# A change to a kernel

A Trainium2 kernel in Tile. Each change is traced through the code before it is run; then its result is given, and at the end why.

## The inputs

From the reference program:

~~~python
D_MODEL = 1024
BATCH = 1
SEQ = 1024
DEPTH = 2
D_INNER = 2 * D_MODEL
D_MLSTM = D_INNER // 2
D_RET = D_INNER - D_MLSTM
N_HEADS_MLSTM = 4
N_HEADS_RET = 4
HD_M = D_MLSTM // N_HEADS_MLSTM
HD_R = D_RET // N_HEADS_RET
CONV_K = 4
CHUNK = 64
EPS = 1e-6
ROPE_BASE = 10000.0
D_IN_PROJ = 5 * D_MLSTM + 2 * N_HEADS_MLSTM + 4 * D_RET
kernel_name = 'hybrid_mlstm_retention_parallel_heads'
_drawn_inputs = setup_inputs
def setup_inputs(seed: int = 0) -> dict:
    key = jax.random.key(seed)
    ks = jax.random.split(key, 16)
    f32 = jnp.float32
    x = jax.random.normal(ks[0], (BATCH, SEQ, D_MODEL), f32)
    c = jax.random.normal(ks[1], (BATCH, D_MODEL), f32)
    offset = jax.random.randint(ks[2], (BATCH, 1), 0, 4096, dtype=jnp.int32)
    positions = offset + jnp.arange(SEQ, dtype=jnp.int32)[None, :]
    w_ada = jax.random.normal(ks[3], (DEPTH, D_MODEL, 3 * D_MODEL), f32) * (0.5 * D_MODEL ** -0.5)
    b_ada = jax.random.normal(ks[4], (DEPTH, 3 * D_MODEL), f32) * 0.02
    norm_g = 1.0 + 0.02 * jax.random.normal(ks[5], (DEPTH, D_MODEL), f32)
    w_in = jax.random.normal(ks[6], (DEPTH, D_MODEL, D_IN_PROJ), f32) * (D_MODEL ** -0.5)
    conv_w = jax.random.normal(ks[7], (DEPTH, CONV_K, 2 * D_MLSTM), f32) * (CONV_K ** -0.5)
    conv_b = jax.random.normal(ks[8], (DEPTH, 2 * D_MLSTM), f32) * 0.02
    b_igate = jax.random.normal(ks[9], (DEPTH, N_HEADS_MLSTM), f32) * 0.1
    b_fgate = (jnp.linspace(3.0, 6.0, N_HEADS_MLSTM, dtype=f32)[None, :]
               + 0.1 * jax.random.normal(ks[10], (DEPTH, N_HEADS_MLSTM), f32))
    gn_m = 1.0 + 0.02 * jax.random.normal(ks[11], (DEPTH, D_MLSTM), f32)
    gn_r = 1.0 + 0.02 * jax.random.normal(ks[12], (DEPTH, D_RET), f32)
    w_out = jax.random.normal(ks[13], (DEPTH, D_INNER, D_MODEL), f32) * (D_INNER ** -0.5)
    final_g = 1.0 + 0.02 * jax.random.normal(ks[14], (D_MODEL,), f32)
    return {'x': x, 'c': c, 'positions': positions, 'w_ada': w_ada, 'b_ada': b_ada,
            'norm_g': norm_g, 'w_in': w_in, 'conv_w': conv_w, 'conv_b': conv_b,
            'b_igate': b_igate, 'b_fgate': b_fgate, 'gn_m': gn_m, 'gn_r': gn_r,
            'w_out': w_out, 'final_g': final_g}
def setup_inputs(seed=0):
    import zlib
    import numpy as np
    out = dict(_drawn_inputs(seed))
    spreads = {}
    factors = {'norm_g': 6.316,
     'conv_b': 64.0,
     'b_igate': 200.0,
     'gn_m': 22.254,
     'gn_r': 8.0,
     'final_g': 24.489}
    for name, (base, spread) in spreads.items():
        noise = np.random.default_rng([zlib.crc32(name.encode()), seed]).standard_normal(out[name].shape)
        drawn = base * np.exp(spread * noise) if base else spread * noise
        out[name] = __import__('jax').numpy.asarray(drawn.astype(out[name].dtype))
    for name, factor in factors.items():
        out[name] = (out[name] * factor).astype(out[name].dtype)
    return out
~~~

## The kernel

This version passes the check below. Parts that the changes do not touch are left out, as marked.

~~~python
import math
from contextlib import ExitStack
import numpy as np
import concourse.bass as bass
import concourse.tile as tile
from concourse import mybir
from concourse.masks import make_identity
from concourse._compat import with_exitstack
F32 = mybir.dt.float32
F32R = mybir.dt.float32r
I32 = mybir.dt.int32
AF = mybir.ActivationFunctionType
# ... lines 13 to 15 left out
P = 128
D = 1024
T = 1024
DEPTH = 2
HD = 256
NH = 4
KT = D // P
HALF = 512
CH = 256
NCH = T // CH
EPS = 1e-6
OFF_MQ, OFF_MK, OFF_MV, OFF_MO, OFF_MZ, OFF_I = 0, 1024, 2048, 3072, 4096, 5120
OFF_RQ, OFF_RK, OFF_RV, OFF_RZ = 5128, 6152, 7176, 8200
MAG_Q = 1.5 * 2.0 ** 17
MAG_I = 1.5 * 2.0 ** 23
BIG = 1e30
GAMMA = [1.0 - 2.0 ** (-5.0 - h) for h in range(NH)]
# ... lines 33 to 42 left out
        for tt in range(2):
# ... lines 44 to 55 left out
def tile_hybrid_trunk(ctx, tc, x, c, positions, w_ada, b_ada, norm_g, w_in, conv_w, conv_b,
                      b_igate, b_fgate, gn_m, gn_r, w_out, final_g, consts, out):
    nc = tc.nc
    V, A, G, PE, Q = nc.vector, nc.scalar, nc.gpsimd, nc.tensor, nc.sync
    x = x[0]
    out = out[0]
    cst = ctx.enter_context(tc.tile_pool(name="cst", bufs=1))
    big = ctx.enter_context(tc.tile_pool(name="big", bufs=60))
    wrk = ctx.enter_context(tc.tile_pool(name="wrk", bufs=2))
    dpool = ctx.enter_context(tc.tile_pool(name="dram", bufs=1, space=DRAM))
    pp = ctx.enter_context(tc.tile_pool(name="pp", bufs=2, space=PSUM))
    pa = ctx.enter_context(tc.tile_pool(name="pa", bufs=4, space=PSUM))
    uid = [0]
# ... lines 69 to 71 left out
    def bt(dt=F32, n=512):
        return big.tile([P, n], dt, tag="b", name=nm("b"))
    def wt(tag, n, bufs, dt=F32):
        return wrk.tile([P, n], dt, tag=tag, bufs=bufs, name=nm(tag))
    def ps_a():
        return pa.tile([P, 512], F32, tag="a", name=nm("pa"))
    def ps_p():
# ... lines 79 to 84 stand in the diff
        PE.matmul(o, lt[1], rt[0], start=False, stop=stop)
    ident = cst.tile([P, P], F32, tag="ident", name="ident")
    make_identity(nc, ident)
    ones = cst.tile([P, P], F32, tag="ones", name="ones")
    V.memset(ones, 1.0)
    mhalf = cst.tile([P, 4], F32, tag="mhalf", name="mhalf")
# ... lines 91 to 98 left out
    ydr = [[[dpool.tile([2, P, HALF], F32, name=f"ydr{l}_{h}_{i}") for i in range(2)] for h in range(8)]
           for l in range(DEPTH)]
    mdr = [dpool.tile([NH, T], F32, name=f"mdr{l}") for l in range(DEPTH)]
    cols, gsh = [], []
    def load_cols(l):
# ... lines 104 to 110 left out
        pt = ps_a()
# ... lines 112 to 120 left out
    for l in range(DEPTH):
        cols.append(load_cols(l))
        gsh.append(cst.tile([P, 2, KT], F32, tag=f"gsh{l}", name=f"gsh{l}"))
# ... lines 124 to 127 left out
    pt = ps_a()
    PE.transpose(pt[:, 0:8], crow[0:8, :], ident[0:8, 0:8])
    cact = cst.tile([P, KT], F32, tag="cact", name="cact")
    cth = cst.tile([P, KT], F32, tag="cth", name="cth")
    A.activation(cth, pt[:, 0:8], AF.Tanh, scale=0.5)
    V.scalar_tensor_tensor(cact, cth, 1.0, pt[:, 0:8], ALU.add, ALU.mult)
    V.tensor_scalar(cact, cact, 0.5, None, ALU.mult)
    def finish_gsh(l, k, psh, psc):
        cl = cols[l][0]
        V.tensor_tensor(gsh[l][:, 1, k:k + 1], psh, cl[:, 104 + k:105 + k], ALU.add)
# ... lines 138 to 155 stand in the diff
        for k in range(KT):
            raw = wt("raw", 512, 3)
            Q.dma_start(raw, w_ada[l, k * P:(k + 1) * P, c0:c0 + 512])
            if k == 0:
                V.tensor_scalar(acc, raw, cact[:, 0:1], None, ALU.mult)
# ... lines 161 to 209 stand in the diff
        for p in range(KT // kk):
            raw = wt("raw", 512, 3)
            Q.dma_start(raw.rearrange("p (a b) -> p a b", a=kk),
                        src[p * kk * P:(p + 1) * kk * P, c0:c0 + n].rearrange("(a p) b -> p a b", p=P))
            wH, wL = wt("wH", 512, 5, F32R), wt("wL", 512, 5, F32R)
            A.copy(wH, raw)
            G.tensor_tensor(wL, raw, f(wH), ALU.subtract)
# ... lines 217 to 229 stand in the diff
        for i in range(2):
            pi = wt("acc", 512, 4, I32)
            Q.dma_start(pi, positions[0:1, i * HALF:(i + 1) * HALF].to_broadcast([P, HALF]))
            ang = wt("th", 512, 4)
            V.tensor_copy(ang, pi)
# ... lines 235 to 237 left out
            a2 = ang
# ... lines 239 to 250 left out
            for which, sh in ((1, 0.0), (0, 0.25)):
                tmp = bt()
                if sh:
                    V.tensor_scalar(turn, turn, sh, None, ALU.add)
                V.tensor_scalar(rnd, turn, MAG_I, -MAG_I, ALU.add, ALU.add)
                V.tensor_tensor(tmp, turn, rnd, ALU.subtract)
# ... lines 257 to 263 stand in the diff
        r3 = raw.rearrange("p (k g) -> p k g", k=KT)
        gH, gL = wt("wgH", KT * 36, 1, F32R), wt("wgL", KT * 36, 1, F32R)
        V.memset(f(gH), 0.0)
        V.memset(f(gL), 0.0)
        gH3 = gH.rearrange("p (k g) -> p k g", k=KT)
        gL3 = gL.rearrange("p (k g) -> p k g", k=KT)
# ... lines 270 to 307 stand in the diff
            V.tensor_tensor_scan(mx[0:4], on4[0:4], uh[0:4], prev.get("mx", 0.0), ALU.mult, ALU.max)
            Q.dma_start(mdr[l][:, half * HALF:(half + 1) * HALF], mx[0:4])
            V.tensor_copy(T4[64:68], mx[0:4])
# ... lines 311 to 316 stand in the diff
            V.tensor_copy(C4[:, half * 4:(half + 1) * 4],
                          pt.rearrange("p (t k h) -> p t k h", t=4, k=4)[:, :, :, 0:4])
        ME = wt("ME", 16, 1)
        M4 = ME.rearrange("p (h j) -> p h j", h=4)
        Q.dma_start(M4, mdr[l].rearrange("h (j c) -> h j c", c=CH)[:, :, CH - 1:CH].rearrange("h j o -> o h j")
                    .to_broadcast([P, 4, 4]))
        eul = wt("eul", 64, 1)
        eul4 = eul.rearrange("p (h t o) -> p h t o", h=4, o=2)
        V.memset(eul, 0.0)
        A.activation(eul4[:, :, :, 0], C4[:, :, 1, :].rearrange("p t h -> p h t"), AF.Exp)
        eH, eL = wt("eH", 64, 1, F32R), wt("eL", 64, 1, F32R)
# ... lines 328 to 330 left out
        em3 = em.rearrange("p (h t) -> p h t", h=4)
# ... lines 332 to 335 left out
        wi = wd[:, 0:24].rearrange("p (h j t) -> p h j t", h=4, j=3)
        we = wd[:, 24:48].rearrange("p (h j t) -> p h j t", h=4, j=3)
        dc = wd[:, 48:56].rearrange("p (h j) -> p h j", h=4)
        for h in range(NH):
            me = M4[:, h, 0:3].unsqueeze(2).to_broadcast([P, 3, 2])
            V.tensor_tensor(wi[:, h], me, C4[:, 2:8, 2, h].rearrange("p (j t) -> p j t", t=2), ALU.subtract)
# ... lines 342 to 372 stand in the diff
                j = half * 2 + jj
                for tt in range(2):
                    o = pt[:, jj * 512 + tt * HD:jj * 512 + (tt + 1) * HD]
# ... lines 376 to 381 stand in the diff
                for tt in range(2):
                    o = pt[:, jj * 512 + tt * HD:jj * 512 + (tt + 1) * HD]
                    if ml:
                        s = gt["eul4"][:, h, 2 * j + tt, 0:1]
                    else:
                        s = kc[:, C_GS + 2 * h + tt:C_GS + 2 * h + tt + 1]
                    A.activation(vH3[:, tt, 0:HD], o, AF.Copy, scale=s)
                    V.scalar_tensor_tensor(vL3[:, tt, 0:HD], o, s, f(vH3[:, tt, 0:HD]), ALU.mult, ALU.subtract)
                if ml:
                    for dst, src in ((vH3, gt["eH"]), (vL3, gt["eL"])):
# ... lines 392 to 398 stand in the diff
    def conv_silu(l, hg, which, m, pt):
        cl = cols[l][0]
        ct = which * 8 + hg * 2 + m
        for half in range(2):
            lo = half * HALF
            acc = wt("acc", 512, 4)
            A.activation(acc, pt[:, lo:lo + HALF], AF.Identity, bias=cl[:, 8 + ct:9 + ct],
                         scale=cl[:, 24 + 48 + ct:25 + 48 + ct])
            for d in range(1, 4):
                wcol = cl[:, 24 + 16 * (3 - d) + ct:25 + 16 * (3 - d) + ct]
                s = d if half == 0 else 0
                V.scalar_tensor_tensor(acc[:, s:], pt[:, lo + s - d:lo + HALF - d], wcol, acc[:, s:], ALU.mult, ALU.add)
            th = wt("th", 512, 4)
            A.activation(th, acc, AF.Tanh, scale=0.5)
# ... lines 413 to 418 stand in the diff
                continue
            if kt[j] is None:
                kH, kL = bt(F32R), bt(F32R)
                kt[j] = (kH.rearrange("p (a b) -> p a b", a=2), kL.rearrange("p (a b) -> p a b", a=2))
            pt = ps_a()
            for tt in range(2):
                PE.transpose(pt[:, tt * P:(tt + 1) * P], src[:, jj * CH + tt * P:jj * CH + (tt + 1) * P], ident)
# ... lines 426 to 432 stand in the diff
            else:
# ... lines 434 to 454 stand in the diff
            s, u = wt("acc", 512, 4), wt("acc", 512, 4)
# ... lines 456 to 462 stand in the diff
            a, b = wt("th", 512, 4), wt("th", 512, 4)
            V.tensor_tensor(a, p1[:, sl], sinT[half], ALU.mult)
            V.tensor_tensor(b, p1[:, sl], cosT[half], ALU.mult)
            V.tensor_tensor(s, s, a, ALU.subtract)
            V.tensor_tensor(u, u, b, ALU.add)
            for m, src in ((0, s), (1, u)):
                t2 = (bt(F32R), bt(F32R))
# ... lines 470 to 514 stand in the diff
                if j > 0:
                    pi = ps_a()
                    for dt in range(2):
                        qq = qT[dt][half]
                        mm3(pi[:, 0:W], (qq[0][:, ts], qq[1][:, ts]), (state[0][:, dt, 0:W], state[1][:, dt, 0:W]),
# ... lines 520 to 547 stand in the diff
                    else:
                        A.copy(nd3[:, tt, 0:W], po[:, 0:W])
# ... lines 550 to 557 stand in the diff
            for tt in range(2):
                V.bn_stats(st6[:, 6 * tt:6 * tt + 6], src[tt])
                V.bn_aggr(mv3[:, tt, :], st6[:, 6 * tt:6 * tt + 6])
            va = wt("va", 2, 2)
            rs = wt("rsd", 2, 2)
            if ml:
# ... lines 564 to 566 left out
                V.tensor_tensor(q, q, gt["em3"][:, h, 2 * j:2 * j + 2], ALU.max)
# ... lines 568 to 570 left out
                V.tensor_scalar(va, va, EPS, None, ALU.add)
                G.tensor_tensor(rs, va, mhalf[:, 0:2], ALU.pow)
                V.tensor_tensor(rs, rs, q, ALU.mult)
            else:
                V.tensor_tensor(va, mv3[:, :, 1], kc[:, C_EPS + 2 * h:C_EPS + 2 * h + 2], ALU.add)
# ... lines 576 to 585 stand in the diff
                    PE.transpose(py[:, ct * CH + tt * P:ct * CH + (tt + 1) * P], n3[:, tt, ct * P:(ct + 1) * P], ident)
            y = wt("th", 512, 4)
# ... lines 588 to 596 stand in the diff
        else:
            banks = [ps_a() for _ in range(4)]
        for k in range(16):
            raw = wt("raw", 512, 3)
            Q.dma_start(raw, w_out[l, k * P:(k + 1) * P, cc * 512:(cc + 1) * 512])
            wH, wL = wt("wH", 512, 5, F32R), wt("wL", 512, 5, F32R)
            split_to((wH, wL), raw)
            if yT[half][k] is None:
                yr = wt("acc", 512, 4)
                Q.dma_start(yr, ydr[l][k // 2][half][k % 2])
                y2 = (bt(F32R), bt(F32R))
                split_to(y2, yr)
                yT[half][k] = y2
            yH, yL = yT[half][k]
# ... lines 611 to 616 stand in the diff
            srcx = x[row * P:(row + 1) * P] if l == 0 else xdr[row]
            Q.dma_start(xr, srcx[:, cc * 512:(cc + 1) * 512])
            tmp = wt("th", 512, 4)
            V.tensor_tensor(tmp, banks[tt], gb[cc], ALU.mult)
            V.tensor_tensor(xr, xr, tmp, ALU.add)
            if l < DEPTH - 1:
                Q.dma_start(xdr[row][:, cc * 512:(cc + 1) * 512], xr)
            A.activation(tmp, xr, AF.Square, accum_out=ss[tt][:, cc:cc + 1])
            xnew[tt][cc] = xr
    def row_rstd(ss, tag):
        s = cst.tile([P, 4], F32, tag=tag, bufs=2, name=nm("s"))
        for tt in range(4):
            V.tensor_tensor(s[:, tt:tt + 1], ss[tt][:, 0:1], ss[tt][:, 1:2], ALU.add)
        rs = cst.tile([P, 4], F32, tag=tag + "r", bufs=2, name=nm("rs"))
# ... lines 631 to 637 stand in the diff
        for tt in range(4):
            row = half * 4 + tt
            for cc in range(2):
                xr = bt()
                Q.dma_start(xr, x[row * P:(row + 1) * P, cc * 512:(cc + 1) * 512])
# ... lines 643 to 680 stand in the diff
            fg = []
            for cc in range(2):
                t = bt()
                Q.dma_start(t, final_g[cc * 512:(cc + 1) * 512].unsqueeze(0).to_broadcast([P, 512]))
                fg.append(t)
        for half in range(2):
# ... lines 687 to 702 stand in the diff
_OUTS = [((1, T, D), 'float32')]
def kernel(**inputs):
    import numpy as _np
    import concourse.bacc as _bacc
# ... lines 707 to 709 left out
    for name in _INS:
        a = _np.ascontiguousarray(inputs[name])
        arrays[f"in_{name}_dram"] = a
        args.append(nc.dram_tensor(f"in_{name}_dram", a.shape, mybir.dt.from_np(a.dtype), kind="ExternalInput").ap())
    a = shape_constants()
    arrays["in_consts_dram"] = a
    args.append(nc.dram_tensor("in_consts_dram", a.shape, mybir.dt.from_np(a.dtype), kind="ExternalInput").ap())
    for i, (shape, dtype) in enumerate(_OUTS):
        dt = mybir.dt.from_np(_np.dtype(dtype))
        args.append(nc.dram_tensor(f"out_{i}_dram", shape, dt, kind="ExternalOutput").ap())
# ... lines 720 to 724 left out
~~~

## The check

Each version is built for the chip and then run in the instruction-level simulator with its race detector on. The run must end, and the outputs must be finite and agree with the reference within bounds. A version can fail by a data race, a semaphore race, a deadlock, NaN or inf, wrong values, a read of memory that it has not written, or a refusal by the build. The simulator fills memory that was never written with NaN and refuses most reads of bytes that still belong to an earlier tile. Tile gives a tile its slot at its first write; tiles of one tag take their slots in the order in which the code first writes them, while other ready work may be reordered; a deadlock over slots is found when the kernel is built. The race detector takes semaphore waits and drains, with what follows from them, as order. Queue order serves between TensorE's matmuls and transposes, except in the row-tile case below; on another engine it does not order a compute instruction's write after an earlier compute instruction's read, whatever the distance. It also counts as data races, when nothing orders them, two engines on one PSUM bank and 32-partition quadrant, reads included; two matmuls from different row tiles of one tiling mode into one bank and quadrant; and two Pool instructions in which different Q7 cores both read or both write the same 16 partitions, the cores being counted from each operand's start partition. A wait on an engine's compute instruction covers its earlier compute instructions. Most reads of SBUF or PSUM bytes last written under another tensor's name are refused, padding included.

## Change 1, to the kernel above

~~~diff
--- before.py
+++ after.py
@@ -79,6 +79,28 @@
         return pp.tile([P, 1024], F32, tag="p", name=nm("pp"))
     def f(ap):
         return ap.bitcast(F32)
+    clock = [0]
+    pending = []
+    def launch(gen, delay=0):
+        uid[0] += 1
+        pending.append([clock[0] + delay, uid[0], gen])
+    def tick():
+        clock[0] += 1
+        while True:
+            due = [p for p in pending if p[0] <= clock[0]]
+            if not due:
+                return
+            p = min(due, key=lambda q: (q[0], q[1]))
+            try:
+                p[0] = clock[0] + next(p[2])
+            except StopIteration:
+                pending.remove(p)
+    def drain():
+        while pending:
+            tick()
+    def run_units(gen):
+        for _ in gen:
+            tick()
     def mm3(o, lt, rt, start, stop):
         PE.matmul(o, lt[0], rt[0], start=start, stop=False)
         PE.matmul(o, lt[0], rt[1], start=False, stop=False)
@@ -138,18 +160,27 @@
         t1 = wt("sm1", 1, 2)
         V.scalar_tensor_tensor(t1, psc, 1.0, cl[:, 112 + k:113 + k], ALU.add, ALU.add)
         V.tensor_tensor(gsh[l][:, 0, k:k + 1], t1, cl[:, k:k + 1], ALU.mult)
-    def ada_columns_pe(l, k):
+    def ada_columns_first(l, k):
+        acc = wt("acc", 512, 4)
+        a2 = acc[:, 0:2 * P]
+        a3 = a2.rearrange("p (w b) -> p w b", w=2)
+        for part in range(4):
+            raw = bt()
+            r4 = raw.rearrange("p (a w b) -> p a w b", a=2, w=2)
+            for which in range(2):
+                Q.dma_start(r4[:, :, which, :], w_ada[l, part * 256:(part + 1) * 256,
+                                                      which * D + k * P:which * D + (k + 1) * P]
+                            .rearrange("(a p) b -> p a b", p=P))
+            for a in range(2):
+                kk = part * 2 + a
+                rr = raw[:, a * 256:(a + 1) * 256]
+                if kk == 0:
+                    V.tensor_scalar(a2, rr, cact[:, 0:1], None, ALU.mult)
+                else:
+                    V.scalar_tensor_tensor(a2, rr, cact[:, kk:kk + 1], a2, ALU.mult, ALU.add)
         pt = ps_a()
         for which in range(2):
-            for part in range(2):
-                raw = bt()
-                r3 = raw.rearrange("p (a b) -> p a b", a=4)
-                Q.dma_start(r3, w_ada[l, part * 512:(part + 1) * 512, which * D + k * P:which * D + (k + 1) * P]
-                            .rearrange("(a p) b -> p a b", p=P))
-                for a in range(4):
-                    kk = part * 4 + a
-                    PE.matmul(pt[:, which:which + 1], r3[:, a, :], cact[:, kk:kk + 1],
-                              start=kk == 0, stop=kk == 7)
+            PE.matmul(pt[:, which:which + 1], a2[:, which * P:(which + 1) * P], ones[:, 0:1], start=True, stop=True)
         finish_gsh(l, k, pt[:, 0:1], pt[:, 1:2])
     def ada_rows(l, c0):
         acc = wt("acc", 512, 4)
@@ -161,49 +192,46 @@
             else:
                 V.scalar_tensor_tensor(acc, raw, cact[:, k:k + 1], acc, ALU.mult, ALU.add)
         return acc
-    def ada_columns_dve(l):
-        for half in range(2):
+    def ada_columns_later(l):
+        for half in range(2):
+            accs = []
+            for which in range(2):
+                accs.append(ada_rows(l, which * D + half * 512))
+                yield 6
             pt = ps_a()
             for which in range(2):
-                acc = ada_rows(l, which * D + half * 512)
                 for i in range(4):
-                    PE.matmul(pt[:, which * 4 + i:which * 4 + i + 1], acc[:, i * P:(i + 1) * P], ones[:, 0:1],
+                    PE.matmul(pt[:, which * 4 + i:which * 4 + i + 1], accs[which][:, i * P:(i + 1) * P], ones[:, 0:1],
                               start=True, stop=True)
             for i in range(4):
                 finish_gsh(l, half * 4 + i, pt[:, i:i + 1], pt[:, 4 + i:5 + i])
-    def gate_rows(l):
-        res = []
+            yield 1
+    def gate_rows(l, res):
         for half in range(2):
             acc = ada_rows(l, 2 * D + half * 512)
             brow = wt("th", 512, 4)
             Q.dma_start(brow[0:1, :], b_ada[l, 2 * D + half * 512:2 * D + (half + 1) * 512].unsqueeze(0))
+            yield 5
             pt = ps_a()
             PE.matmul(pt, ones, acc, start=True, stop=False)
             PE.matmul(pt, ones[0:1, :], brow[0:1, :], start=False, stop=True)
             g = bt()
             V.tensor_copy(g, pt)
             res.append(g)
-        return res
-    def rstd_cols(ss, n):
-        ms = wt("ms", 4, 2)
-        V.tensor_scalar(ms[:, 0:n], ss, 1.0 / D, EPS, ALU.mult, ALU.add)
-        rs = wt("rs", 4, 2)
-        G.tensor_tensor(rs[:, 0:n], ms[:, 0:n], mhalf[:, 0:n], ALU.pow)
-        return rs
-    def norm_half(l, xt, sst, hT, half):
+    def norm_scale(xt, sst):
         for tt in range(4):
             for cc in range(2):
                 V.tensor_scalar(xt[tt][cc], xt[tt][cc], sst[tt], None, ALU.mult)
-        for k in range(KT):
-            pt = ps_a()
-            for tt in range(4):
-                PE.transpose(pt[:, tt * P:(tt + 1) * P], xt[tt][k // 4][:, (k % 4) * P:(k % 4 + 1) * P], ident)
-            hf = wt("acc", 512, 4)
-            V.tensor_scalar(hf, pt, gsh[l][:, 0, k:k + 1], gsh[l][:, 1, k:k + 1], ALU.mult, ALU.add)
-            hH, hL = bt(F32R), bt(F32R)
-            A.copy(hH, hf)
-            G.tensor_tensor(hL, hf, f(hH), ALU.subtract)
-            hT[k][half] = (hH, hL)
+    def norm_tile(l, xt, hT, half, k):
+        pt = ps_a()
+        for tt in range(4):
+            PE.transpose(pt[:, tt * P:(tt + 1) * P], xt[tt][k // 4][:, (k % 4) * P:(k % 4 + 1) * P], ident)
+        hf = wt("acc", 512, 4)
+        V.tensor_scalar(hf, pt, gsh[l][:, 0, k:k + 1], gsh[l][:, 1, k:k + 1], ALU.mult, ALU.add)
+        hH, hL = bt(F32R), bt(F32R)
+        A.copy(hH, hf)
+        G.tensor_tensor(hL, hf, f(hH), ALU.subtract)
+        hT[k][half] = (hH, hL)
     def load_w(src, c0, n):
         kk = 512 // n
         res = []
@@ -217,13 +245,14 @@
             for a in range(kk):
                 res.append((wH[:, a * n:(a + 1) * n], wL[:, a * n:(a + 1) * n]))
         return res
-    def proj_block(l, c0, hT):
-        w = load_w(w_in[l], c0, P)
-        pt = ps_p()
-        for half in range(2):
-            for k in range(KT):
-                mm3(pt[:, half * HALF:(half + 1) * HALF], w[k], hT[k][half], k == 0, k == KT - 1)
-        return pt
+    def half_block(pt, w, hT, half, k0, k1):
+        for k in range(k0, k1):
+            mm3(pt[:, half * HALF:(half + 1) * HALF], w[k], hT[k][half], k == 0, k == KT - 1)
+    def proj_units(pt, w, hT):
+        for half in range(2):
+            for k0 in (0, 4):
+                half_block(pt, w, hT, half, k0, k0 + 4)
+                yield
     rdr = [[dpool.tile([P, HALF], F32, name=f"rdr{i}{j}") for i in range(2)] for j in range(2)]
     def rotary_tables():
         c1, c2, c3 = two_pi_split()
@@ -257,7 +286,7 @@
                 V.tensor_scalar(tmp, tmp, 0.49999994, -0.49999994, ALU.min, ALU.max)
                 A.activation(tmp, tmp, AF.Sin, scale=2.0 * math.pi)
                 Q.dma_start(rdr[which][i], tmp)
-    def gates(l, hT):
+    def gate_weights(l):
         raw = wt("wgr", KT * 8, 1)
         Q.dma_start(raw.rearrange("p (k g) -> p k g", k=KT),
                     w_in[l, :, OFF_I:OFF_I + 8].rearrange("(k p) g -> p k g", p=P))
@@ -270,38 +299,43 @@
         for s, d in ((4, 0), (0, 32)):
             V.tensor_copy(gH3[:, :, d:d + 4], r3[:, :, s:s + 4])
             V.tensor_tensor(gL3[:, :, d:d + 4], r3[:, :, s:s + 4], f(gH3[:, :, d:d + 4]), ALU.subtract)
+        return gH3, gL3
+    def gate_chain(l, pgs, gt):
         bg = cols[l][1]
         COL = wt("COL", 8 * 16, 1)
         C4 = COL.rearrange("p (t k h) -> p t k h", t=8, k=4)
         prev = {}
-        on4 = None
-        for half in range(2):
-            pg = ps_a()
-            for k in range(KT):
-                mm3(pg[0:36, :], (gH3[:, k, :], gL3[:, k, :]), hT[k][half], k == 0, k == KT - 1)
+        fbs, lis_, es = [], [], []
+        for half in range(2):
+            pg = pgs[half]
             fb, li, e = bt(), bt(), bt()
             A.activation(fb[0:4], pg[0:4, :], AF.Identity, bias=bg[0:4, :])
             A.activation(li[32:36], pg[32:36, :], AF.Identity, bias=bg[32:36, :])
             A.activation(e[0:4], fb[0:4], AF.Abs)
             A.activation(e[0:4], e[0:4], AF.Exp, scale=-1.0)
-            A.activation(e[0:4], e[0:4], AF.Ln, bias=ones[0:4, 0:1])
+            fbs.append(fb)
+            lis_.append(li)
+            es.append(e)
+        for half in range(2):
+            A.activation(es[half][0:4], es[half][0:4], AF.Ln, bias=ones[0:4, 0:1])
+        on4 = bt()
+        V.memset(on4[0:4], 1.0)
+        T4s = []
+        for half in range(2):
+            fb, li, e = fbs[half], lis_[half], es[half]
             lf, lfq = fb, bt()
             V.scalar_tensor_tensor(lf[0:4], fb[0:4], 0.0, e[0:4], ALU.min, ALU.subtract)
             V.tensor_scalar(lfq[0:4], lf[0:4], MAG_Q, -MAG_Q, ALU.add, ALU.add)
             V.tensor_tensor(lf[0:4], lf[0:4], lfq[0:4], ALU.subtract)
-            if on4 is None:
-                on4 = bt()
-                V.memset(on4[0:4], 1.0)
             bq, br = bt(), bt()
             V.tensor_tensor_scan(bq[0:4], on4[0:4], lfq[0:4], prev.get("bq", 0.0), ALU.mult, ALU.add)
             V.tensor_tensor_scan(br[0:4], on4[0:4], lf[0:4], prev.get("br", 0.0), ALU.mult, ALU.add)
             liq, lir = bt(), bt()
             V.tensor_scalar(liq[0:4], li[32:36], MAG_Q, -MAG_Q, ALU.add, ALU.add)
-            lis = bt()
-            V.tensor_copy(lis[0:4], li[32:36])
-            V.tensor_tensor(lir[0:4], lis[0:4], liq[0:4], ALU.subtract)
+            V.tensor_copy(lir[0:4], li[32:36])
+            V.tensor_tensor(lir[0:4], lir[0:4], liq[0:4], ALU.subtract)
             T4, uh, mx = bt(), bt(), bt()
-            V.memset(T4, 0.0)
+            G.memset(T4, 0.0)
             V.tensor_tensor(uh[0:4], liq[0:4], bq[0:4], ALU.subtract)
             V.tensor_copy(T4[0:4], uh[0:4])
             V.tensor_tensor(T4[32:36], lir[0:4], br[0:4], ALU.subtract)
@@ -311,6 +345,10 @@
             V.tensor_tensor(uh[0:4], bq[0:4], mx[0:4], ALU.add)
             V.tensor_tensor(T4[96:100], uh[0:4], br[0:4], ALU.add)
             prev = {"bq": bq[0:4, 511:512], "br": br[0:4, 511:512], "mx": mx[0:4, 511:512]}
+            T4s.append(T4)
+        yield 7
+        for half in range(2):
+            T4 = T4s[half]
             pt = ps_a()
             for i in range(4):
                 PE.transpose(pt[:, i * P:(i + 1) * P], T4[:, i * P:(i + 1) * P], ident)
@@ -342,31 +380,39 @@
             V.tensor_tensor(we[:, h], C4[:, 0:6, 0, h].rearrange("p (j t) -> p j t", t=2), me, ALU.subtract)
         V.tensor_tensor(dc, M4[:, :, 0:2], M4[:, :, 1:3], ALU.subtract)
         A.activation(wd[:, 0:56], wd[:, 0:56], AF.Exp)
-        return dict(C4=C4, eul4=eul4, eH=eH, eL=eL, em3=em3, wi=wi, we=we, dc=dc)
-    def gate_path(l, hg, hT, ml):
-        res = [[None, None], [None, None]]
-        for m in range(2):
-            off = (hg % 4) * HD + m * P
-            pz = proj_block(l, (OFF_MZ if ml else OFF_RZ) + off, hT)
-            for half in range(2):
-                sl = slice(half * HALF, (half + 1) * HALF)
-                th = wt("th", 512, 4)
-                A.activation(th, pz[:, sl], AF.Tanh, scale=0.5)
-                g = wt("g", 512, 5)
-                V.scalar_tensor_tensor(g, th, 1.0, pz[:, sl], ALU.add, ALU.mult)
-                res[m][half] = g
-            if ml:
-                po = proj_block(l, OFF_MO + off, hT)
-                for half in range(2):
-                    sl = slice(half * HALF, (half + 1) * HALF)
-                    th = wt("th", 512, 4)
-                    A.activation(th, po[:, sl], AF.Tanh, scale=0.5)
-                    V.scalar_tensor_tensor(res[m][half], th, 1.0, res[m][half], ALU.add, ALU.mult)
-        return res
-    def v_path(l, hg, hT, ml, gt):
-        h = hg % 4
+        gt.update(C4=C4, eul4=eul4, eH=eH, eL=eL, em3=em3, wi=wi, we=we, dc=dc)
+    def z_evac(pz, res, m):
+        for half in range(2):
+            sl = slice(half * HALF, (half + 1) * HALF)
+            th = wt("th", 512, 4)
+            A.activation(th, pz[:, sl], AF.Tanh, scale=0.5)
+            g = wt("g", 512, 5)
+            V.scalar_tensor_tensor(g, th, 1.0, pz[:, sl], ALU.add, ALU.mult)
+            res[m][half] = g
+    def o_evac(po, res, m):
+        for half in range(2):
+            sl = slice(half * HALF, (half + 1) * HALF)
+            th = wt("th", 512, 4)
+            A.activation(th, po[:, sl], AF.Tanh, scale=0.5)
+            V.scalar_tensor_tensor(res[m][half], th, 1.0, res[m][half], ALU.add, ALU.mult)
+    def zcol(hg, m):
+        return (OFF_MZ if hg < 4 else OFF_RZ) + (hg % 4) * HD + m * P
+    def ocol(hg, m):
+        return OFF_MO + hg * HD + m * P
+    def gate_path(l, hg, hT, res, m0=0):
+        for m in range(m0, 2):
+            w = load_w(w_in[l], zcol(hg, m), P)
+            pz = ps_p()
+            yield from proj_units(pz, w, hT)
+            z_evac(pz, res, m)
+            if hg < 4:
+                w = load_w(w_in[l], ocol(hg, m), P)
+                po = ps_p()
+                yield from proj_units(po, w, hT)
+                o_evac(po, res, m)
+    def v_path(l, hg, hT, gt, vs):
+        h, ml = hg % 4, hg < 4
         w = load_w(w_in[l], (OFF_MV if ml else OFF_RV) + h * HD, HD)
-        vs = []
         for half in range(2):
             pt = ps_p()
             for jj in range(2):
@@ -376,6 +422,8 @@
                     ts = slice(jj * CH + tt * P, jj * CH + (tt + 1) * P)
                     for k in range(KT):
                         mm3(o, (hT[k][half][0][:, ts], hT[k][half][1][:, ts]), w[k], k == 0, k == KT - 1)
+                    if tt == 0:
+                        yield
                 vH, vL = bt(F32R, 516), bt(F32R, 516)
                 vH3 = vH.rearrange("p (a b) -> p a b", a=2)
                 vL3 = vL.rearrange("p (a b) -> p a b", a=2)
@@ -392,7 +440,7 @@
                         V.tensor_copy(dst[:, :, HD:HD + 2],
                                       f(src.rearrange("p (h t o) -> p h t o", h=4, o=2)[:, h, 2 * j:2 * j + 2, :]))
                 vs.append((vH3, vL3))
-        return vs
+                yield
     def split_to(dst, src):
         A.copy(dst[0], src)
         G.tensor_tensor(dst[1], src, f(dst[0]), ALU.subtract)
@@ -413,6 +461,8 @@
             V.scalar_tensor_tensor(acc, th, 1.0, acc, ALU.add, ALU.mult)
             yield half, acc
     def k_transposes(src, m, half, kt, h, ml, gt):
+        if False:
+            yield 0
         for jj in range(2):
             j = half * 2 + jj
             if j == NCH - 1:
@@ -426,7 +476,7 @@
             p3 = pt[:, 0:CH].rearrange("p (a b) -> p a b", a=2)
             dH, dL = kt[j][0][:, :, m * P:(m + 1) * P], kt[j][1][:, :, m * P:(m + 1) * P]
             if ml:
-                kw = wt("mx", 516, 4)[:, 0:CH]
+                kw = wt("kw", 512, 1)[:, 0:CH]
                 k3 = kw.rearrange("p (a b) -> p a b", a=2)
                 V.tensor_tensor(k3, p3, gt["we"][:, h, j, :].unsqueeze(2).to_broadcast([P, 2, P]), ALU.mult)
                 split_to((dH, dL), k3)
@@ -434,21 +484,22 @@
                 gw = float(np.float32(GAMMA[h] ** CH))
                 A.activation(dH, p3, AF.Copy, scale=gw)
                 V.scalar_tensor_tensor(dL, p3, gw, f(dH), ALU.mult, ALU.subtract)
-    def qk_ml(l, hg, which, hT, gt, kt):
-        res = [[None, None], [None, None]]
+    def qk_ml(l, hg, which, hT, gt, kt, res):
         for m in range(2):
-            pt = proj_block(l, (OFF_MK if which else OFF_MQ) + hg * HD + m * P, hT)
+            w = load_w(w_in[l], (OFF_MK if which else OFF_MQ) + hg * HD + m * P, P)
+            pt = ps_p()
+            yield from proj_units(pt, w, hT)
             for half, acc in conv_silu(l, hg, which, m, pt):
                 t2 = (bt(F32R), bt(F32R))
                 split_to(t2, acc)
                 res[m][half] = t2
                 if which:
-                    k_transposes(acc, m, half, kt, hg, True, gt)
-        return res
-    def qk_ret(l, h, which, hT, kt, cosT, sinT):
+                    launch(k_transposes(acc, m, half, kt, hg, True, gt), 2 + half)
+    def qk_ret(l, h, which, hT, kt, res, cosT, sinT):
         base = (OFF_RK if which else OFF_RQ) + h * HD
-        res = [[None, None], [None, None]]
-        p0 = proj_block(l, base, hT)
+        w = load_w(w_in[l], base, P)
+        p0 = ps_p()
+        yield from proj_units(p0, w, hT)
         su = []
         for half in range(2):
             sl = slice(half * HALF, (half + 1) * HALF)
@@ -456,7 +507,9 @@
             V.tensor_tensor(s, p0[:, sl], cosT[half], ALU.mult)
             V.tensor_tensor(u, p0[:, sl], sinT[half], ALU.mult)
             su.append((s, u))
-        p1 = proj_block(l, base + P, hT)
+        w = load_w(w_in[l], base + P, P)
+        p1 = ps_p()
+        yield from proj_units(p1, w, hT)
         for half in range(2):
             sl = slice(half * HALF, (half + 1) * HALF)
             s, u = su[half]
@@ -470,45 +523,69 @@
                 split_to(t2, src)
                 res[m][half] = t2
                 if which:
-                    k_transposes(src, m, half, kt, h, False, None)
-        return res
-    def attention(l, hg, ml, gt, qT, kT, kt, vs, gp):
-        h = hg % 4
+                    launch(k_transposes(src, m, half, kt, h, False, None), 2 + half)
+    def load_rotary(rot):
+        for which in range(2):
+            for i in range(2):
+                t = wt("dm", 512, 2) if which == 0 else wt("nd", 516, 1) if i == 0 else wt("kw", 512, 1)
+                Q.dma_start(t[:, 0:HALF], rdr[which][i])
+                rot[which].append(t[:, 0:HALF])
+    def attention(l, hg, gt, qT, kT, kt, vs, gp, rot):
+        h, ml = hg % 4, hg < 4
         W = HD + 2 if ml else HD
-        state = None
-        cf = None
-        for j in range(NCH):
+        sds = [None] * NCH
+        nrm = [None] * NCH
+        st = {"state": None, "cf": None}
+        def scores(j):
             half, jo = j // 2, (j % 2) * CH
             if ml:
-                mc = wt("mx", 516, 4)[:, 0:CH]
-                Q.dma_start(mc, mdr[l][h:h + 1, j * CH:(j + 1) * CH].to_broadcast([P, CH]))
-                dm = wt("mx", 516, 4)[:, 0:384]
-                G.affine_select(dm[:, 0:256], mc, [[1, 256]], ALU.is_ge, BIG, base=0, channel_multiplier=-1)
-                G.affine_select(dm[:, 256:384], mc[:, 128:256], [[1, 128]], ALU.is_ge, BIG, base=0, channel_multiplier=-1)
+                dm = wt("dm", 512, 2)[:, 0:384]
+                Q.dma_start(dm[:, 0:256], mdr[l][h:h + 1, j * CH:(j + 1) * CH].to_broadcast([P, CH]))
+                Q.dma_start(dm[:, 256:384], mdr[l][h:h + 1, j * CH + P:(j + 1) * CH].to_broadcast([P, P]))
+                G.affine_select(dm[:, 0:256], dm[:, 0:256], [[1, 256]], ALU.is_ge, BIG, base=0, channel_multiplier=-1)
+                G.affine_select(dm[:, 256:384], dm[:, 256:384], [[1, 128]], ALU.is_ge, BIG, base=0, channel_multiplier=-1)
                 for tt, sl in ((0, slice(0, 256)), (1, slice(256, 384))):
                     A.activation(dm[:, sl], dm[:, sl], AF.Exp, scale=-1.0, bias=gt["C4"][:, 2 * j + tt, 0, h:h + 1])
                 dmat = dm
             else:
                 dmat = rmask
             ps = ps_a()
-            for st, sl, t0 in ((0, slice(0, 256), 0), (1, slice(256, 384), P)):
+            for si, sl, t0 in ((0, slice(0, 256), 0), (1, slice(256, 384), P)):
                 for dt in range(2):
                     kk, qq = kT[dt][half], qT[dt][half]
-                    ks = slice(jo + st * P, jo + (st + 1) * P)
+                    ks = slice(jo + si * P, jo + (si + 1) * P)
                     qs = slice(jo + t0, jo + CH)
                     mm3(ps[:, sl], (kk[0][:, ks], kk[1][:, ks]), (qq[0][:, qs], qq[1][:, qs]), dt == 0, dt == 1)
             sd = wt("th", 512, 4)[:, 0:384]
             V.tensor_tensor(sd, ps[:, 0:384], dmat, ALU.mult)
             sH, sL = wt("sH", 384, 2, F32R), wt("sL", 384, 2, F32R)
             split_to((sH, sL), sd)
-            if j < NCH - 1:
+            sds[j] = (sH, sL)
+        def update(j):
+            if j == 0:
+                st["cf"] = wt("cf", 516, 1).rearrange("p (a b) -> p a b", a=2)
+            cf = st["cf"]
+            cH, cL = wt("cH", 516, 1, F32R), wt("cL", 516, 1, F32R)
+            new = (cH.rearrange("p (a b) -> p a b", a=2), cL.rearrange("p (a b) -> p a b", a=2))
+            for dt in range(2):
+                pu = ps_a()
+                for tt in range(2):
+                    kk = kt[j]
+                    mm3(pu[:, 0:W], (kk[0][:, tt, dt * P:(dt + 1) * P], kk[1][:, tt, dt * P:(dt + 1) * P]),
+                        (vs[j][0][:, tt, 0:W], vs[j][1][:, tt, 0:W]), tt == 0, tt == 1)
                 if j == 0:
-                    cf = wt("cf", 516, 1).rearrange("p (a b) -> p a b", a=2)
-                cH, cL = wt("cH", 516, 1, F32R), wt("cL", 516, 1, F32R)
-                new = (cH.rearrange("p (a b) -> p a b", a=2), cL.rearrange("p (a b) -> p a b", a=2))
-            nd = wt("mx", 516, 4) if ml else None
-            nd3 = nd.rearrange("p (a b) -> p a b", a=2) if ml else None
-            pin = []
+                    A.copy(cf[:, dt, 0:W], pu[:, 0:W])
+                else:
+                    dec = gt["dc"][:, h, j - 1:j] if ml else float(np.float32(GAMMA[h] ** CH))
+                    V.scalar_tensor_tensor(cf[:, dt, 0:W], cf[:, dt, 0:W], dec, pu[:, 0:W], ALU.mult, ALU.add)
+            split_to((new[0][:, :, 0:W], new[1][:, :, 0:W]), cf[:, :, 0:W])
+            st["state"] = new
+        def values(j):
+            half, jo = j // 2, (j % 2) * CH
+            state = st["state"]
+            sH, sL = sds[j]
+            nd3 = wt("nd", 516, 1).rearrange("p (a b) -> p a b", a=2) if ml else None
+            src = []
             for tt in range(2):
                 ts = slice(jo + tt * P, jo + (tt + 1) * P)
                 pi = None
@@ -520,28 +597,12 @@
                             dt == 0, ml and dt == 1)
                     if ml:
                         A.activation(nd3[:, tt, 0:W], pi[:, 0:W], AF.Copy, scale=gt["wi"][:, h, j - 1, tt:tt + 1])
-                pin.append(pi)
-            if j < NCH - 1:
-                for dt in range(2):
-                    pu = ps_a()
-                    for tt in range(2):
-                        kk = kt[j]
-                        mm3(pu[:, 0:W], (kk[0][:, tt, dt * P:(dt + 1) * P], kk[1][:, tt, dt * P:(dt + 1) * P]),
-                            (vs[j][0][:, tt, 0:W], vs[j][1][:, tt, 0:W]), tt == 0, tt == 1)
-                    if j == 0:
-                        A.copy(cf[:, dt, 0:W], pu[:, 0:W])
-                    else:
-                        dec = gt["dc"][:, h, j - 1:j] if ml else float(np.float32(GAMMA[h] ** CH))
-                        V.scalar_tensor_tensor(cf[:, dt, 0:W], cf[:, dt, 0:W], dec, pu[:, 0:W], ALU.mult, ALU.add)
-                split_to((new[0][:, :, 0:W], new[1][:, :, 0:W]), cf[:, :, 0:W])
-            src = []
-            for tt in range(2):
                 acc = not ml and j > 0
-                po = pin[tt] if acc else ps_a()
-                for st in range(tt + 1):
-                    so = (tt * P if st == 0 else 256)
+                po = pi if acc else ps_a()
+                for si in range(tt + 1):
+                    so = (tt * P if si == 0 else 256)
                     mm3(po[:, 0:W], (sH[:, so:so + P], sL[:, so:so + P]),
-                        (vs[j][0][:, st, 0:W], vs[j][1][:, st, 0:W]), st == 0 and not acc, st == tt)
+                        (vs[j][0][:, si, 0:W], vs[j][1][:, si, 0:W]), si == 0 and not acc, si == tt)
                 if ml:
                     if j > 0:
                         V.tensor_tensor(nd3[:, tt, 0:W], po[:, 0:W], nd3[:, tt, 0:W], ALU.add)
@@ -550,8 +611,6 @@
                     src.append(nd3[:, tt, 0:HD])
                 else:
                     src.append(po[:, 0:HD])
-            if j < NCH - 1:
-                state = new
             st6 = wt("st6", 12, 2)
             mv = wt("mv", 4, 2)
             mv3 = mv.rearrange("p (a b) -> p a b", a=2)
@@ -576,10 +635,13 @@
                 G.tensor_tensor(rs, va, mhalf[:, 0:2], ALU.pow)
             nmu = wt("nmu", 2, 2)
             V.scalar_tensor_tensor(nmu, mv3[:, :, 0], -1.0, rs, ALU.mult, ALU.mult)
-            n = wt("n", 512, 1)
-            n3 = n.rearrange("p (a b) -> p a b", a=2)
+            n3 = wt("n", 512, 1).rearrange("p (a b) -> p a b", a=2)
             for tt in range(2):
                 A.activation(n3[:, tt, :], src[tt], AF.Identity, scale=rs[:, tt:tt + 1], bias=nmu[:, tt:tt + 1])
+            nrm[j] = n3
+        def finish(j):
+            half, jo = j // 2, (j % 2) * CH
+            n3 = nrm[j]
             py = ps_a()
             for ct in range(2):
                 for tt in range(2):
@@ -588,9 +650,28 @@
             for ct in range(2):
                 V.scalar_tensor_tensor(y[:, ct * CH:(ct + 1) * CH], py[:, ct * CH:(ct + 1) * CH], gn_col(l, hg, ct),
                                        gp[ct][half][:, jo:jo + CH], ALU.mult, ALU.mult)
-            Q.dma_start(ydr[l][hg][half][:, :, jo:jo + CH].rearrange("c p t -> p c t"),
-                        y.rearrange("p (c t) -> p c t", c=2))
-    def out_group(l, half, cc, yT, gb, xnew, ss):
+            last = Q.dma_start(ydr[l][hg][half][:, :, jo:jo + CH].rearrange("c p t -> p c t"),
+                               y.rearrange("p (c t) -> p c t", c=2))
+            if hg == 3 and j == NCH - 1:
+                with tc.issue_after(last.ins):
+                    load_rotary(rot)
+        scores(0)
+        yield 1
+        scores(1)
+        yield 1
+        for j in range(NCH):
+            values(j)
+            yield 1
+            if j < NCH - 1:
+                update(j)
+                yield 1
+            else:
+                yield 1
+            if j + 2 < NCH:
+                scores(j + 2)
+            finish(j)
+            yield 1
+    def out_units(l, half, cc, yT, gb, xnew, ss):
         if cc == 0:
             t2 = [ps_p(), ps_p()]
             banks = [t2[i // 2][:, (i % 2) * 512:(i % 2 + 1) * 512] for i in range(4)]
@@ -611,6 +692,7 @@
             for tt in range(4):
                 ts = slice(tt * P, (tt + 1) * P)
                 mm3(banks[tt], (yH[:, ts], yL[:, ts]), (wH, wL), k == 0, k == 15)
+            yield
         for tt in range(4):
             row = half * 4 + tt
             xr = bt()
@@ -631,7 +713,23 @@
         V.tensor_scalar(s, s, 1.0 / D, EPS, ALU.mult, ALU.add)
         G.tensor_tensor(rs, s, mhalf, ALU.pow)
         return [rs[:, tt:tt + 1] for tt in range(4)]
+    def norm_later(l, xt, ss, hT, half):
+        sst = row_rstd(ss, "nrm")
+        norm_scale(xt, sst)
+        yield 4
+        for k in range(KT):
+            norm_tile(l, xt, hT, half, k)
+            yield 1
+    def final_rows(xn, ss, half, fg):
+        sst = row_rstd(ss, "nrm")
+        for tt in range(4):
+            row = half * 4 + tt
+            for cc in range(2):
+                V.scalar_tensor_tensor(xn[tt][cc], xn[tt][cc], sst[tt], fg[cc], ALU.mult, ALU.mult)
+                Q.dma_start(out[row * P:(row + 1) * P, cc * 512:(cc + 1) * 512], xn[tt][cc])
+    manual = ctx.enter_context(tc.manual_schedule(engines={mybir.EngineType.PE}))
     hT = [[None, None] for _ in range(KT)]
+    xts = []
     for half in range(2):
         xt = [[None, None] for _ in range(4)]
         ss = [cst.tile([P, 2], F32, tag="ss", bufs=8, name=nm("ss")) for _ in range(4)]
@@ -643,38 +741,61 @@
                 tmp = wt("th", 512, 4)
                 A.activation(tmp, xr, AF.Square, accum_out=ss[tt][:, cc:cc + 1])
                 xt[tt][cc] = xr
-        sst = row_rstd(ss, "nrm")
-        if half == 0:
+        norm_scale(xt, row_rstd(ss, "nrm"))
+        xts.append(xt)
+    for l in range(DEPTH):
+        gt = {}
+        gp = [[None, None], [None, None]]
+        gw = gate_weights(l)
+        wz, wo = load_w(w_in[l], zcol(0, 0), P), load_w(w_in[l], ocol(0, 0), P)
+        pgs = [ps_a(), ps_a()]
+        pz, po = ps_p(), ps_p()
+        def first(half, k):
+            mm3(pgs[half][0:36, :], (gw[0][:, k, :], gw[1][:, k, :]), hT[k][half], k == 0, k == KT - 1)
+            half_block(pz, wz, hT, half, k, k + 1)
+            half_block(po, wo, hT, half, k, k + 1)
+        if l == 0:
             for k in range(KT):
-                ada_columns_pe(0, k)
-        norm_half(0, xt, sst, hT, half)
-    for l in range(DEPTH):
-        gt = gates(l, hT)
+                ada_columns_first(0, k)
+                for half in range(2):
+                    norm_tile(0, xts[half], hT, half, k)
+                for half in range(2):
+                    first(half, k)
+                tick()
+        else:
+            for half in range(2):
+                for k in range(KT):
+                    first(half, k)
+                    tick()
+                if half == 0:
+                    drain()
+        launch(gate_chain(l, pgs, gt))
+        z_evac(pz, gp, 0)
+        o_evac(po, gp, 0)
         if l == 0:
             rotary_tables()
+        gb = []
         for hg in range(8):
             ml = hg < 4
-            h = hg % 4
-            if hg == 4:
+            if hg == 0:
                 rot = [[], []]
-                for which in range(2):
-                    for i in range(2):
-                        t = wt("mx", 516, 4)[:, 0:HALF]
-                        Q.dma_start(t, rdr[which][i])
-                        rot[which].append(t)
-            gp = gate_path(l, hg, hT, ml)
-            vs = v_path(l, hg, hT, ml, gt)
+            if hg > 0:
+                gp = [[None, None], [None, None]]
+            run_units(gate_path(l, hg, hT, gp, 1 if hg == 0 else 0))
+            vs = []
+            run_units(v_path(l, hg, hT, gt, vs))
             kt = [None] * NCH
-            if ml:
-                kT = qk_ml(l, h, 1, hT, gt, kt)
-                qT = qk_ml(l, h, 0, hT, gt, None)
-            else:
-                kT = qk_ret(l, h, 1, hT, kt, *rot)
-                qT = qk_ret(l, h, 0, hT, None, *rot)
-            attention(l, hg, ml, gt, qT, kT, kt, vs, gp)
-            if hg == 4 and l + 1 < DEPTH:
-                ada_columns_dve(l + 1)
-        gb = gate_rows(l)
+            kT = [[None, None], [None, None]]
+            qT = [[None, None], [None, None]]
+            for which, res in ((1, kT), (0, qT)):
+                if ml:
+                    run_units(qk_ml(l, hg, which, hT, gt, kt, res))
+                else:
+                    run_units(qk_ret(l, hg % 4, which, hT, kt, res, *rot))
+            launch(attention(l, hg, gt, qT, kT, kt, vs, gp, rot))
+            if hg == 1 and l + 1 < DEPTH:
+                launch(ada_columns_later(l + 1))
+        launch(gate_rows(l, gb))
         yT = [[None] * 16, [None] * 16]
         nhT = [[None, None] for _ in range(KT)]
         if l == DEPTH - 1:
@@ -687,16 +808,11 @@
             xn = [[None, None] for _ in range(4)]
             ss = [cst.tile([P, 2], F32, tag="ss", bufs=8, name=nm("ss")) for _ in range(4)]
             for cc in range(2):
-                out_group(l, half, cc, yT, gb, xn, ss)
-            sst = row_rstd(ss, "nrm")
+                run_units(out_units(l, half, cc, yT, gb, xn, ss))
             if l < DEPTH - 1:
-                norm_half(l + 1, xn, sst, nhT, half)
+                launch(norm_later(l + 1, xn, ss, nhT, half))
             else:
-                for tt in range(4):
-                    row = half * 4 + tt
-                    for cc in range(2):
-                        V.scalar_tensor_tensor(xn[tt][cc], xn[tt][cc], sst[tt], fg[cc], ALU.mult, ALU.mult)
-                        Q.dma_start(out[row * P:(row + 1) * P, cc * 512:(cc + 1) * 512], xn[tt][cc])
+                final_rows(xn, ss, half, fg)
         hT = nhT
 _INS = ['x', 'c', 'positions', 'w_ada', 'b_ada', 'norm_g', 'w_in', 'conv_w', 'conv_b', 'b_igate', 'b_fgate',
         'gn_m', 'gn_r', 'w_out', 'final_g']
~~~

### Trace

1. Hunks in order.
- Scheduler helpers `clock`, `pending`, `launch`, `tick`, `drain`, `run_units`: host Python only.
- `ada_columns_first`: one "acc" tile, four "b" tiles per k, one "a" bank.
- `ada_columns_later`, `gate_rows`: generators. `norm_half` becomes `norm_scale` and `norm_tile`; `rstd_cols` goes.
- `half_block`, `proj_units`: a projection in four units.
- `gate_weights`, `gate_chain`: the gates split; `lis` goes; `T4` cleared on Pool.
- `z_evac`, `o_evac`, `gate_path`, `v_path`: tags "g" (5), "th" (4), "p" (2), "b" (60).
- `k_transposes` delayed, with tag "kw" (1). `qk_ml`, `qk_ret` as generators.
- `load_rotary`: "dm" (2), "nd" (1), "kw" (1) replace "mx" (4).
- `attention` split into `scores`, `update`, `values`, `finish`.
- `out_units`, `norm_later`, `final_rows`; `manual_schedule` on PE; the driver loop.

2. `ada_columns_first`. `raw` is viewed "p (a w b)", so `raw[:, a*256:(a+1)*256]` is [w, b] for row block part*2+a; it is scaled by `cact[:, kk:kk + 1]`, kk = 0..7. Both `which` DMAs fill the whole tile. The matmul with `ones[:, 0:1]` sums partitions into one column per `which`. The second `start=True` clears the bank's written bits, but the first column is already complete and nothing accumulates onto it. The Trainium skill's PSUM page says only bits are cleared, not data. Values hold.

3. First phase, layer 0. "a" banks: `pgs` 2, plus one transient for ada or norm: 3 of 4. "p": `pz`, `po`, 2 of 2. "wH": `wz` 2 + `wo` 2 = 4 of 5. "b": `xts` 16, and hT grows by 4 per k; the eight cc = 0 tiles end at k = 3, so 40 at k = 7. `first` opens each bank with k == 0 alone, and the six accumulating halves sit in six banks. Fine.

4. Are `gt` entries present before use? `gate_chain` runs step 1 at tick 1 and, after `yield 7`, step 2 at tick 8. `gate_path(..., 1)` for hg 0 gives 4 z ticks and 4 o ticks, so `gt.update` happens at tick 8; the first reader is `v_path`'s evacuation, later. In the chain `lir` is copied to partitions 0:4 before the subtract, so both inputs start in one quadrant. `G.memset(T4, 0.0)` precedes the row copies and Tile orders Pool before Vector. "b" peak there: 32 + 6 + 1 + 16 = 55.

5. Attention steps: `scores(0)`, `scores(1)` at ticks 1, 2; values 0, update 0, scores 2 with finish 0 at 3, 4, 5; j = 1 at 6, 7, 8; j = 2 at 9, 10, 11; j = 3 at 12, 13, 14. Is `rot` filled before `qk_ret` indexes it? For hg 4: gate path 8 ticks, `v_path` 8, four units of p0: the first `cosT[half]` read comes at tick 20, the loads at 14. The lists are shared by reference. Closed by `load_rotary(rot)` in `finish(3)` of hg 3.

6. Slots of the rotary tiles. Last "dm" use in hg 3 is step 8, "nd" is step 12 (`n3` copies it out there), and "kw" is in the k transposes before launch. Heads 4 to 7 touch none of the three: `dmat = rmask`, `nd3` only if ml, `kw` only if ml. Layer 1 writes them again after the last rotary read. `dm` is filled by two broadcasts, columns 0:256 and then j*CH+P onward, which reproduces `mc[:, 128:256]`; the selects are in place at identical addresses. Space: 4·2064 = 8256 bytes go, 2048 + 4096 + 2064 = 8208 come.

7. Single-buffer state. "n": `values(j)` writes and `finish(j)` reads before `values(j+1)`. "sH": two live, and `values(j)` frees one before `scores(j + 2)`. "cH": `values(1)` reads update 0's state before `update(1)` writes. `dc` index j-1 in update j is unchanged. All agree.

8. "b" peak per head: hT 32, vs 8, kt 6, kT 8, qT 8 = 62 against 60. Deadlock with PE now fixed in order? The pair over the limit is `qT[1][1]` (half 1). It frees up when kT half 0 (4 tiles) ends at `scores(1)`. PE order to there: one z unit, `scores(0)`, one z unit, `scores(1)`, all reading half 0 only; `pz` takes a "p" slot already evacuated. The Scalar and Vector work of those scores allocates no "b" and may pass the waiting copy. `qT[1][1]` is first needed by `scores(2)`, tick 5. For hg 7, hT is dead, so `out_units` is not held. No cycle.

9. "g": 5 slots, previous head 4, the next head's m = 0 needs 2: a sixth. Half 0 of the old `gp` ends at `finish(1)`, tick 8. Does PE reach it? In ml heads units 5 to 8 write `po` in the other "p" slot; in retention heads they write m = 1's `pz` there. Neither waits. For m = 1 the sixth tile waits for `finish(3)`, tick 14. In ml heads `po` of m = 1 uses the slot freed by the first `o_evac`; in retention heads `v_path` half 0 uses the slot of m = 0 and half 1 reuses it after `vs[1]` is evacuated (tick 12), needing only "b" slots that steps 4 to 10 have released. `finish(3)` is reached.

10. "acc": `su` holds 4. The k transposes read s and u at +2 and +3, while q's s, u are first written after 4 more ticks. `ada_columns_later` (steps at ticks 1, 7, 13, 14, 20, 26 of hg 2) holds at most 2 and ends before k's first convolution at tick 28. "th": `gate_rows` holds one across a yield; others are step-local.

11. `out_units`. cc == 1 takes all four "a" banks, so no pending generator may need one. Attention of hg 7 ends at tick 14 and `gate_rows` at tick 11, within the 16 ticks of cc 0; `norm_later` for half 0 runs at 1, 5..12 of half 1's cc 0. `gb[cc]` is present by tick 16. `ydr` of hg 7 is read at k = 14, after 14 ticks, so `finish(1)` and `finish(3)` precede it in code. "b" in half 1: at most 32 + 8 + 2 + 16 = 58.

12. Layer 1 start: `first(0, k)` uses half 0's tiles, complete; `drain()` fills `hT[k][1]` before `first(1, k)`. `pgs` plus a norm bank makes 3 of 4. At the end of layer 1 nothing is pending that writes output.

13. Forecast. No fault found. The riskiest access is `qT[1][1]` at the 62-tile peak under fixed PE order; it is closed by `scores(1)` reading only half 0 and ending kT half 0. Next is the sixth "g" tile, closed by `finish(1)` lying before any PE wait. The printed lines do not show the internals of `manual_schedule` and `issue_after`; a pass is expected.

Verdict before the run: it passes the check (chance of passing: 85 in 100).

### Result

The version passed the check.

## Why change 1 passed

A near version deadlocked:

~~~text
DeadlockException: Deadlock detected!
Tile dm_1124_5975 (needed by I-5976, InstDMACopy from kernel.py::537) is waiting for a slot of tag 'dm' of pool 'wrk' (bufs=2); all of that tag's slots are held by dm_1113_5942, dm_1114_5944.
Tile wH_1201_6369 (needed by I-6371, InstTensorCopy from kernel.py::243) is waiting for a slot of tag 'wH' of pool 'wrk' (bufs=5); all of that tag's slots are held by wH_1121_5958, wH_1154_6138, wH_1157_6144, wH_1195_6357, wH_1198_6363.
Tile raw_1251_6745 (needed by I-6746, InstDMACopy from kernel.py::240) is waiting for a slot of tag 'raw' of pool 'wrk' (bufs=3); all of that tag's slots are held by raw_1200_6367, raw_1203_6373, raw_1248_6739.
[cut]
~~~

From that version to this one:

~~~diff
--- before.py
+++ after.py
@@ -525,5 +525,11 @@
                 if which:
                     launch(k_transposes(src, m, half, kt, h, False, None), 2 + half)
-    def attention(l, hg, gt, qT, kT, kt, vs, gp):
+    def load_rotary(rot):
+        for which in range(2):
+            for i in range(2):
+                t = wt("dm", 512, 2) if which == 0 else wt("nd", 516, 1) if i == 0 else wt("kw", 512, 1)
+                Q.dma_start(t[:, 0:HALF], rdr[which][i])
+                rot[which].append(t[:, 0:HALF])
+    def attention(l, hg, gt, qT, kT, kt, vs, gp, rot):
         h, ml = hg % 4, hg < 4
         W = HD + 2 if ml else HD
@@ -645,6 +651,9 @@
                 V.scalar_tensor_tensor(y[:, ct * CH:(ct + 1) * CH], py[:, ct * CH:(ct + 1) * CH], gn_col(l, hg, ct),
                                        gp[ct][half][:, jo:jo + CH], ALU.mult, ALU.mult)
-            Q.dma_start(ydr[l][hg][half][:, :, jo:jo + CH].rearrange("c p t -> p c t"),
-                        y.rearrange("p (c t) -> p c t", c=2))
+            last = Q.dma_start(ydr[l][hg][half][:, :, jo:jo + CH].rearrange("c p t -> p c t"),
+                               y.rearrange("p (c t) -> p c t", c=2))
+            if hg == 3 and j == NCH - 1:
+                with tc.issue_after(last.ins):
+                    load_rotary(rot)
         scores(0)
         yield 1
@@ -769,11 +778,6 @@
         for hg in range(8):
             ml = hg < 4
-            if hg == 4:
+            if hg == 0:
                 rot = [[], []]
-                for which in range(2):
-                    for i in range(2):
-                        t = (wt("dm", 512, 2) if which == 0 else wt("nd", 516, 1) if i == 0 else wt("kw", 512, 1))[:, 0:HALF]
-                        Q.dma_start(t, rdr[which][i])
-                        rot[which].append(t)
             if hg > 0:
                 gp = [[None, None], [None, None]]
@@ -789,5 +793,5 @@
                 else:
                     run_units(qk_ret(l, hg % 4, which, hT, kt, res, *rot))
-            launch(attention(l, hg, gt, qT, kT, kt, vs, gp))
+            launch(attention(l, hg, gt, qT, kT, kt, vs, gp, rot))
             if hg == 1 and l + 1 < DEPTH:
                 launch(ada_columns_later(l + 1))
~~~

Four rotary tiles share the tags "dm" (2 slots), "nd" and "kw" (1 each), and hold them from their load to head 7's `qk_ret`. They must take those slots only after head 3's attention, a generator that runs during head 4's ticks. Here `load_rotary(rot)` runs in `finish(3)` under `if hg == 3 and j == NCH - 1:`, tick 14. Head 3's last "dm" write is `scores(3)`, tick 8, and its last "nd" write is `values(3)`, tick 12. The first `cosT[half]` read follows tick 20, and `rot` passes the lists by reference.

The near version loaded at the top of the loop under `if hg == 4:`, before head 3's attention had ticked. By the code, `dm_1113_5942` and `dm_1114_5944` are those loads, and `dm_1124_5975` is head 3's `scores(0)`: line 537 of the near version is the first `Q.dma_start` there, and heads 4 to 7 write no other "dm" tile. Head 3's values matmuls, earlier in PE's fixed order, then need, through `sd`, a slot that only later retention work would release; the "wH" and "raw" waits are likely downstream. The rule is in the message: the wait is for a slot of 'dm' whose slots are all held. `tc.issue_after(last.ins)` also keeps the loads behind the last store on that queue; moving the loads without it was not run.

On a chip. No chip run of this version is shown, and a pass in the simulator leaves that open.

The trace in hindsight. The forecast was right. Steps 5 and 6 decided it: loads at tick 14, last "dm" use at step 8, "nd" at step 12, first `cosT[half]` read after tick 20, all of which recount correctly. Step 13 ranked `qT[1][1]` and the sixth "g" tile as riskiest, while the near version broke at the rotary slots; both of those peaks are settled by the pass at build level. Step 8's claim that Scalar and Vector work "may pass the waiting copy" rested on builder freedom, and step 13 left `manual_schedule` and `issue_after` unseen.

To carry over. When work is deferred in generators under a fixed PE order, and long-lived tiles would hold all of a tag's slots until work that stands behind a deferred write of that tag, place those tiles after that write in the order the code actually executes, not the order of the outer loop.
